# A change to a kernel

A Trainium2 kernel in Tile. Each change is traced through the code before it is run; then its result is given, and at the end why.

## The inputs

From the reference program:

~~~python
D_MODEL = 1024
BATCH = 1
SEQ = 512
DEPTH = 2
CHUNK = 128
N_MIXERS = 2
N_SGU_LAYERS = (DEPTH + 1) // 2
N_RET_LAYERS = DEPTH // 2
EPS = 1e-6
SGU_WIDTH = D_MODEL
SGU_GROUPS = 8
SGU_GROUP_DIM = SGU_WIDTH // SGU_GROUPS
RET_HEADS = 4
RET_QK_DIM = D_MODEL // RET_HEADS
RET_V_DIM = 2 * D_MODEL // RET_HEADS
RET_QK_WIDTH = RET_HEADS * RET_QK_DIM
RET_V_WIDTH = RET_HEADS * RET_V_DIM
RET_IN_WIDTH = 2 * RET_QK_WIDTH + 2 * RET_V_WIDTH
ROPE_BASE = 10000.0
FFN_HIDDEN = -(-8 * D_MODEL // (3 * 256)) * 256
kernel_name = "hybrid_sgu_retention_trunk"
_drawn_inputs = setup_inputs
def setup_inputs(seed: int = 0) -> dict:
    key = jax.random.key(seed)
    ks = jax.random.split(key, 16)
    f32 = jnp.float32
    def nrm(k, shape, scale):
        return jax.random.normal(k, shape, f32) * scale
    na, nb = N_SGU_LAYERS, N_RET_LAYERS
    x = jax.random.normal(ks[0], (BATCH, SEQ, D_MODEL), f32)
    positions = jnp.broadcast_to(jnp.arange(SEQ, dtype=jnp.int32), (BATCH, SEQ))
    return {
        "x": x,
        "positions": positions,
        "mix_norm_g": 1.0 + nrm(ks[1], (DEPTH, D_MODEL), 0.02),
        "ffn_norm_g": 1.0 + nrm(ks[2], (DEPTH, D_MODEL), 0.02),
        "final_norm_g": 1.0 + nrm(ks[3], (D_MODEL,), 0.02),
        "sgu_w_in": nrm(ks[4], (na, D_MODEL, 2 * SGU_WIDTH), D_MODEL ** -0.5),
        "sgu_w_s": nrm(ks[5], (na, SGU_GROUPS, CHUNK, CHUNK), CHUNK ** -0.5),
        "sgu_b_s": 1.0 + nrm(ks[6], (na, SGU_GROUPS, CHUNK), 0.02),
        "sgu_ln_g": 1.0 + nrm(ks[7], (na, SGU_WIDTH), 0.02),
        "sgu_ln_b": nrm(ks[8], (na, SGU_WIDTH), 0.02),
        "sgu_w_out": nrm(ks[9], (na, SGU_WIDTH, D_MODEL), SGU_WIDTH ** -0.5),
        "ret_w_in": nrm(ks[10], (nb, D_MODEL, RET_IN_WIDTH), D_MODEL ** -0.5),
        "ret_gn_g": 1.0 + nrm(ks[11], (nb, RET_V_WIDTH), 0.02),
        "ret_w_out": nrm(ks[12], (nb, RET_V_WIDTH, D_MODEL), RET_V_WIDTH ** -0.5),
        "ffn_w_gu": nrm(ks[13], (DEPTH, D_MODEL, 2 * FFN_HIDDEN), D_MODEL ** -0.5),
        "ffn_w_down": nrm(ks[14], (DEPTH, FFN_HIDDEN, D_MODEL), FFN_HIDDEN ** -0.5),
    }
def setup_inputs(seed=0):
    import zlib
    import numpy as np
    out = dict(_drawn_inputs(seed))
    spreads = {}
    factors = {'ffn_norm_g': 2.939,
     'final_norm_g': 3.003,
     'sgu_b_s': 3.881,
     'sgu_ln_g': 5.808,
     'sgu_ln_b': 6.458,
     'ret_gn_g': 7.015}
    for name, (base, spread) in spreads.items():
        noise = np.random.default_rng([zlib.crc32(name.encode()), seed]).standard_normal(out[name].shape)
        drawn = base * np.exp(spread * noise) if base else spread * noise
        out[name] = __import__('jax').numpy.asarray(drawn.astype(out[name].dtype))
    for name, factor in factors.items():
        out[name] = (out[name] * factor).astype(out[name].dtype)
    return out
~~~

## The kernel

This version passes the check below. Parts that the changes do not touch are left out, as marked.

~~~python
from contextlib import ExitStack
import concourse.bass as bass
import concourse.tile as tile
from concourse import mybir
from concourse.masks import make_identity
from concourse._compat import with_exitstack
F32 = mybir.dt.float32
F32R = mybir.dt.float32r
I32 = mybir.dt.int32
AF = mybir.ActivationFunctionType
ALU = mybir.AluOpType
PSUM = bass.MemoryType.PSUM
P = 128
T = 512
D = 1024
NC = T // P
KD = D // P
FF = 2816
KF = FF // P
HEADS = 4
GROUPS = 8
WAKE = 5
PREP = 5
FETCH = 8
ADD = 8
STEP = 3
LOAD = 3
HIGH = 6
SUM = 7
N_GEN = 38
N_TMP = 5
L6 = 0
L4 = 0
EPS = 1e-6
INV2PI = 0.15915494309189535
TWOPI = 6.283185307179586
def inv2pi_parts():
    parts, rest, bit = [], INV2PI_EXACT, 14
    for _ in range(5):
        whole = rest >> (EXACT_BITS - bit)
        parts.append(float(whole) * 2.0 ** -bit)
        rest -= whole << (EXACT_BITS - bit)
        bit += 12
    return parts
EXACT_BITS = 96
INV2PI_EXACT = 0x28BE60DB9391054A7F09D5F4
class Job:
    def __init__(self, run, steps=(), work=True):
        self.run, self.steps, self.work = run, list(steps), work
class Chain:
    going = []
    def __init__(self, *steps):
        self.steps = list(steps)
        self.step()
        Chain.going.append(self)
    def step(self):
        if self.steps:
            self.steps.pop(0)()
    def finish(self):
        while self.steps:
            self.step()
    @staticmethod
    def all_step():
        going, Chain.going = Chain.going, []
        for c in going:
            c.step()
        Chain.going = [c for c in going + Chain.going if c.steps]
def pipeline(jobs):
    weighted = [j for j in jobs if j.steps]
    leads = sorted({n for j in weighted for n, _ in j.steps})
    at = dict.fromkeys(leads, 0)
    done = 0
    for job in jobs:
        for n in leads if done else leads[::-1]:
            while at[n] < min(len(weighted), done + n):
                for m, step in weighted[at[n]].steps:
                    if m == n:
                        step()
                at[n] += 1
        if job.steps:
            done += 1
        if job.work:
            Chain.all_step()
        job.run()
@with_exitstack
def trunk(ctx, tc, x, positions, mix_g, ffn_g, fin_g, sgu_w_in, sgu_w_s, sgu_b_s, sgu_ln_g, sgu_ln_b,
          sgu_w_out, ret_w_in, ret_gn_g, ret_w_out, ffn_w_gu, ffn_w_down, invf, decay, out):
    nc = tc.nc
    const = ctx.enter_context(tc.tile_pool(name="const", bufs=1))
    xpool = ctx.enter_context(tc.tile_pool(name="xpool", bufs=1))
    gen = ctx.enter_context(tc.tile_pool(name="gen", bufs=N_GEN))
    xp = ctx.enter_context(tc.tile_pool(name="xp", bufs=2))
    tmp = ctx.enter_context(tc.tile_pool(name="tmp", bufs=N_TMP))
    small = ctx.enter_context(tc.tile_pool(name="small", bufs=2))
    psp = ctx.enter_context(tc.tile_pool(name="psp", bufs=1, space=PSUM))
    W2 = 2 * T
    H = T // 2
    def G(name, dtype=F32, shape=(P, 2, T)):
        return gen.tile(list(shape), dtype, tag="g", name=name)
    def XT(name, shape=(P, KD, T)):
        return xp.tile(list(shape), F32R, tag="x", name=name)
    def TMP(name):
        return tmp.tile([P, T], F32, tag="t", name=name)
    ps_free = [0, 1, 2, 3]
    ps_held = []
    def PS(name, shape=(P, 2, T)):
        s = ps_free.pop(0)
        t = psp.tile(list(shape), F32, tag=f"ps{s}", name=name)
        ps_held.append((t, s))
        return t
    def done(*tiles):
        for t in tiles:
            i = next(i for i, (u, _) in enumerate(ps_held) if u is t)
            ps_free.append(ps_held.pop(i)[1])
    def f32(t):
        return t.bitcast(F32)
    jobs = []
    def then(fn, work=False):
        jobs.append(Job(fn, work=work))
    late = []
    def late_one():
        if late:
            late.pop(0)()
    ident = const.tile([P, P], F32, name="ident")
    make_identity(nc, ident)
    ones = const.tile([P, P], F32, name="ones")
    nc.gpsimd.memset(ones, 1.0)
    eps = const.tile([P, 1], F32, name="eps")
    nc.gpsimd.memset(eps, EPS)
    onesr = const.tile([P, P], F32R, name="onesr")
    nc.vector.tensor_copy(onesr, ones)
    nc.scalar.activation(const.tile([P, 1], F32, name="first"), ones[:, 0:1], AF.Gelu_apprx_tanh)
    wake = PS("wake")
    for _ in range(WAKE):
        nc.tensor.matmul(wake[:, 0, 0:P], ones, ones, start=True, stop=True)
    done(wake)
    rows_in = {}
    def load_rows(queue, name, *srcs):
        n = sum(w.shape[0] * w.shape[1] for w in srcs) // P
        rows_in[name] = const.tile([n, P], F32, name=f"{name}_rows")
        r = 0
        for w in srcs:
            k = w.shape[0] * w.shape[1] // P
            queue.dma_start(rows_in[name][r:r + k], w.rearrange("l (m p) -> (l m) p", p=P))
            r += k
    def rows_to_cols(name):
        n = rows_in[name].shape[0]
        ps = PS(f"{name}_ps")
        nc.tensor.transpose(ps[:, 0, 0:n], rows_in[name], ident[0:n, 0:n])
        cols = const.tile([P, n], F32, name=f"{name}_cols")
        nc.vector.tensor_copy(cols, ps[:, 0, 0:n])
        done(ps)
        return lambda m: cols[:, m:m + 1]
    def fetch_tile(name, w, k0, nk, slices):
        wr = G(f"wr_{name}")
        c = 0
        for c0, n in slices:
            src = w[k0 * P:(k0 + nk) * P, c0:c0 + n].rearrange("(a p) n -> p a n", p=P)
            nc.sync.dma_start(wr[:, 0:nk, c:c + n], src)
            c += n
        return wr
    def halves(src, name, nk=2, cols=None):
        wh, wl = G(f"wh_{name}", F32R), G(f"wl_{name}", F32R)
        h, l, s = wh[:, 0:nk, :], wl[:, 0:nk, :], src[:, 0:nk, :]
        def high():
            if cols is None:
                nc.scalar.activation(h, s, AF.Copy)
            else:
                for a in range(nk):
                    nc.scalar.activation(h[:, a, :], s[:, a, :], AF.Copy, scale=cols[a])
        def low():
            if cols is None:
                nc.vector.tensor_tensor(l, s, f32(h), ALU.subtract)
            else:
                for a in range(nk):
                    nc.vector.scalar_tensor_tensor(l[:, a, :], s[:, a, :], cols[a], f32(h[:, a, :]), ALU.mult, ALU.subtract)
        return (wh, wl), high, low
    class Weights:
        def __init__(self, name, w, k0, slices, col_of=None):
            self.name, self.w, self.k0, self.slices = name, w, k0, slices
            self.cols = None if col_of is None else [col_of(k0 + a) for a in range(2)]
        def fetch(self):
            self.raw = fetch_tile(self.name, self.w, self.k0, 2, self.slices)
        def high(self):
            (self.h, self.l), high, self.low = halves(self.raw, self.name, 2, self.cols)
            high()
        def job(self, run):
            return Job(run, [(FETCH, self.fetch), (HIGH, self.high), (PREP, lambda: self.low())])
    def three(o, ah, al, bh, bl, start, stop):
        nc.tensor.matmul(o, ah, bh, start=start, stop=False, skip_group_check=True)
        nc.tensor.matmul(o, ah, bl, start=False, stop=False, skip_group_check=True)
        nc.tensor.matmul(o, al, bh, start=False, stop=stop, skip_group_check=True)
    xn = {}
    X = xpool.tile([P, NC, D], F32, name="X")
    def project_t(name, w, slices, evac, col_of=None, halves=False, mid=None):
        ws = [Weights(f"{name}_{kp}", w, 2 * kp, slices, col_of) for kp in range(KD // 2)]
        ps = []
        def run(kp, t0, t1):
            if not ps:
                ps.extend(PS(f"ps_{name}_{i}") for i in range(2))
            for m in range(4):
                o = ps[m // 2][:, m % 2, t0:t1]
                for a in range(2):
                    k = 2 * kp + a
                    sl = slice(m * P, (m + 1) * P)
                    first = k == 0 and (t1 == T)
                    three(o, ws[kp].h[:, a, sl], ws[kp].l[:, a, sl], xn["h"][:, k, t0:t1], xn["l"][:, k, t0:t1],
                          first, k == KD - 1)
        for kp in range(KD // 2):
            if halves:
                jobs.append(ws[kp].job(lambda kp=kp: run(kp, H, T)))
                if kp in (0, 2):
                    then(late_one)
            else:
                jobs.append(ws[kp].job(lambda kp=kp: run(kp, 0, T)))
            if mid and kp in mid:
                then(mid[kp])
        rest = []
        if halves:
            for kp in range(KD // 2):
                rest.append(Job(lambda kp=kp: run(kp, 0, H)))
                if mid and ("h", kp) in mid:
                    rest.append(Job(mid["h", kp], work=False))
        rest.append(Job(lambda: (evac(ps), done(*ps)), work=False))
        if not halves:
            jobs.extend(rest)
        return rest
    def project_n(name, w, slices, evac, col_of=None):
        ws = [Weights(f"{name}_{kp}", w, 2 * kp, slices, col_of) for kp in range(KD // 2)]
        ps = []
        def run(kp):
            if not ps:
                ps.extend(PS(f"ps_{name}_{i}") for i in range(2))
            for c in range(NC):
                natural_step(ps[c // 2][:, c % 2, :], c, kp, (ws[kp].h, ws[kp].l))
        for kp in range(KD // 2):
            jobs.append(ws[kp].job(lambda kp=kp: run(kp)))
        then(lambda: (evac(ps), done(*ps)))
    def natural_step(o, c, kp, w):
        wh, wl = w
        for a in range(2):
            k = 2 * kp + a
            sl = slice(c * P, (c + 1) * P)
            three(o, xn["h"][:, k, sl], xn["l"][:, k, sl], wh[:, a, :], wl[:, a, :], k == 0, k == KD - 1)
    ORDER = ("P1", "P7", "P6", "Q4", "P5", "P2", "P3")
    LATER = ("P1", "P7", "P6", "P2", "P5", "Q4", "P3")
    BLOCKS = {"P1": ("11",), "P7": ("22", "12"), "P6": ("22", "12", "11"), "Q4": ("22", "12", "11", "21"),
              "P5": ("12", "11"), "P2": ("21",), "P3": ("22",)}
    FROM = {"P6": "P7", "Q4": "P6"}
    def seven(name, w, groups, c1, c2, A, evac, mid=None, look=3, turned=False, order=ORDER, dma=(), onto=(),
              between=()):
        later = {"P6": L6, "Q4": L4} if "P6" in onto else {}
        steps = [(g, s, min(2, len(up) - s)) for g, (up, low) in enumerate(groups) for s in range(0, len(up), 2)]
        chain = {"P1": "X", "P7": "Y", "P6": "X", "Q4": "Y", "P5": "X", "P2": "Z", "P3": "X"}
        asks = [(p, g) for p in order for g in range(len(groups))]
        raw = {}
        parts = {}
        acc = {}
        def source(b, g, s, nk):
            k0 = groups[g][int(b[0]) - 1][s]
            c0 = (c1, c2)[int(b[1]) - 1]
            return w[k0 * P:(k0 + nk) * P, c0:c0 + T].rearrange("(a p) n -> p a n", p=P)
        def load(p, b, g, s, nk):
            raw[p, b, g, s] = G(f"wr_{name}_{p}{b}_{g}_{s}")
            nc.sync.dma_start(raw[p, b, g, s][:, 0:nk, :], source(b, g, s, nk))
        def add(p, b, g, s, nk):
            nc.gpsimd.dma_start(raw[p, 0, g, s][:, 0:nk, :], source(b, g, s, nk), accum_op=ALU.add)
        def fetch(p, g, s, nk):
            bs = BLOCKS[p]
            def first():
                load(p, bs[0], g, s, nk)
                raw[p, 0, g, s] = raw[p, bs[0], g, s]
            def second(b):
                return lambda: load(p, b, g, s, nk)
            if p in dma:
                n = len(bs) - 1
                return [(ADD + STEP * (n - 1) + LOAD, first)] + [
                    (ADD + STEP * (n - 1 - i), lambda b=b: add(p, b, g, s, nk)) for i, b in enumerate(bs[1:])]
            if p in FROM:
                return [(FETCH, second("21"))] if p == "Q4" and p not in onto else []
            if p == "P5":
                return [(FETCH, first)]
            return [(FETCH, first)] + [(FETCH, second(b)) for b in bs[1:]]
        def prepare(p, g, s, nk):
            lows = {}
            def plus(a, b):
                a, b = raw[a][:, 0:nk, :], raw[b][:, 0:nk, :]
                nc.vector.tensor_tensor(a, a, b, ALU.add)
            def total():
                if p in FROM:
                    raw[p, 0, g, s] = raw[FROM[p], 0, g, s]
                if p == "P7":
                    plus((p, 0, g, s), (p, "12", g, s))
                elif p == "P5":
                    plus((p, 0, g, s), ("P1", "11", g, s))
                elif p == "P6" and p not in onto:
                    plus((p, 0, g, s), ("P1", "11", g, s))
                elif p == "Q4" and p not in onto:
                    plus((p, 0, g, s), (p, "21", g, s))
            def high():
                parts[p, g, s], high_, lows[0] = halves(raw[p, 0, g, s], f"{name}_{p}_{g}_{s}", nk)
                high_()
            def low():
                lows[0]()
                for q in onto:
                    if FROM[q] == p:
                        add(p, BLOCKS[q][-1], g, s, nk)
            return ([] if p in dma else [(SUM, total)]) + [(HIGH, high), (PREP, low)]
        opens = ("P1", "P7", "P2")
        closes = ("Q4", "P2", "P3")
        chain = {"P1": "X", "P7": "Y", "P6": "X", "Q4": "Y", "P5": "X", "P2": "Z", "P3": "X"}
        def matmuls(p, g, s, nk, c):
            o = acc[chain[p]]
            ah, al = A(p, g)
            wh, wl = parts[p, g, s]
            cs = slice(c * P, (c + 1) * P)
            first = p in opens and (g, s) == steps[0][0:2]
            last = p in closes and (g, s, nk) == steps[-1]
            if not turned:
                for a in range(nk):
                    three(o[:, c, :], ah[:, s + a, cs], al[:, s + a, cs], wh[:, a, :], wl[:, a, :],
                          first and a == 0, last and a == nk - 1)
                return
            for m in (2 * c, 2 * c + 1):
                ms = slice(m * P, (m + 1) * P)
                for a in range(nk):
                    three(o[:, m, :], wh[:, a, ms], wl[:, a, ms], ah[:, s + a, :], al[:, s + a, :],
                          first and a == 0 and m == 2 * c, last and a == nk - 1)
        def run(i):
            p, (g, s, nk) = order[i // len(steps)], steps[i % len(steps)]
            if p in opens and i % len(steps) == 0:
                acc[chain[p]] = PS(f"{chain[p]}_{name}", (P, 4, H) if turned else (P, 2, T))
            if s == 0:
                j = asks.index((p, g))
                for q in asks[j:j + look]:
                    A(*q, ask=True)
            n = i % len(steps)
            if p != order[-1]:
                for c in range(2):
                    matmuls(p, g, s, nk, c)
                if n == len(steps) - 1:
                    evac(p, acc, None)
                    if p in closes:
                        done(acc[chain[p]])
            elif n < len(steps) - 2:
                for c in range(2):
                    matmuls(p, g, s, nk, c)
            elif n == len(steps) - 1:
                for c in range(2):
                    for st_ in steps[-2:]:
                        matmuls(p, *st_, c)
                    evac(p, acc, c)
                done(acc["X"])
            if mid and (p, n) in mid:
                mid[p, n]()
        for i in range(len(order) * len(steps)):
            p, st_ = order[i // len(steps)], steps[i % len(steps)]
            jobs.append(Job(lambda i=i: run(i), [(n - later.get(p, 0), step) for n, step in fetch(p, *st_) + prepare(p, *st_)]))
            if p == order[0] and i % len(steps) == len(steps) - 1:
                jobs.extend(between)
    def rows(k0, n):
        return [(list(range(k0, k0 + n // 2)), list(range(k0 + n // 2, k0 + n)))]
    def combos(name, quarter, sizes):
        made = {}
        sums = {}
        def new(n, g, dtype=F32):
            return G(f"{name}_{n}_{g}", dtype, (P, 4, H))[:, 0:sizes[g], :]
        def summed(n, g, a, b, op, dst=None):
            sums[n, g] = new(n, g) if dst is None else sums[dst, g]
            nc.vector.tensor_tensor(sums[n, g], a, b, op)
        def A(p, g, ask=False):
            if (p, g) not in made:
                sign = -1.0 if p in ("P5", "P3") else 1.0
                h, l = new(f"{p}h", g, F32R), new(f"{p}l", g, F32R)
                def src():
                    if p in ("P1", "Q4", "P2"):
                        return quarter(g, *{"P1": (0, 0), "Q4": (1, 1), "P2": (0, 1)}[p])
                    return sums[{"P7": "S3", "P6": "S2", "P5": "S1", "P3": "S2"}[p], g]
                def total():
                    if p == "P7":
                        summed("S3", g, quarter(g, 0, 0), quarter(g, 1, 0), ALU.subtract)
                    elif p == "P6":
                        summed("S1", g, quarter(g, 1, 0), quarter(g, 1, 1), ALU.subtract)
                        summed("S2", g, sums["S1", g], quarter(g, 0, 0), ALU.subtract)
                    elif p == "P3":
                        summed("S4", g, sums["S2", g], quarter(g, 0, 1), ALU.add, "S2")
                def high():
                    nc.scalar.activation(h, src(), AF.Copy, scale=sign)
                def low():
                    if sign == 1.0:
                        nc.vector.tensor_tensor(l, src(), f32(h), ALU.subtract)
                    else:
                        nc.vector.scalar_tensor_tensor(l, src(), sign, f32(h), ALU.mult, ALU.subtract)
                made[p, g] = Chain(*([total] if p in ("P7", "P6", "P3") else []), high, low), (h, l)
            chain, hl = made[p, g]
            if not ask:
                chain.finish()
            return hl
        return A
    def into_x(name, w, groups, A, ready=None, mid=None, look=3, halves=(0, 1)):
        norm = chunk_norm(name, ready) if ready else None
        def plus(i, j, ps, op, cs=(0, 1)):
            c0 = 2 * halves[i]
            q = X[:, c0 + cs[0]:c0 + cs[-1] + 1, j * T:(j + 1) * T]
            nc.vector.tensor_tensor(q, q, ps[:, cs[0]:cs[-1] + 1, :], op)
        def evac(p, acc, c):
            if p == "P1":
                t, q = G(f"s1_{name}"), X[:, 2 * halves[0]:2 * halves[0] + 2, 0:T]
                Chain(lambda: nc.scalar.activation(t, acc["X"], AF.Copy), lambda: nc.vector.tensor_tensor(q, q, t, ALU.add))
            elif p == "P7":
                plus(1, 1, acc["Y"], ALU.subtract)
            elif p == "P6":
                plus(1, 0, acc["X"], ALU.add)
            elif p == "Q4":
                plus(1, 0, acc["Y"], ALU.add)
                if norm:
                    norm(3, 0)
                    norm(2, 0)
            elif p == "P5" and norm:
                for k in (1, 0):
                    plus(1, 1, acc["X"], ALU.subtract, (k,))
                    norm(2 + k, 1)
            elif p == "P5":
                plus(1, 1, acc["X"], ALU.subtract)
            elif p == "P2":
                plus(0, 0, acc["Z"], ALU.add)
                if norm:
                    norm(0, 0)
                    norm(1, 0)
            elif norm:
                plus(0, 1, acc["X"], ALU.subtract, (c,))
                norm(c, 1)
            elif c == 1:
                plus(0, 1, acc["X"], ALU.subtract)
        mid = dict(mid or {})
        n = sum((len(up) + 1) // 2 for up, low in groups)
        if norm:
            for at in (("P2", n - 2), ("P2", n - 1)):
                mid[at] = late_one
        if n > 2:
            seven(name, w, groups, 0, T, A, evac, mid, look, dma=("P7",), onto=("P6", "Q4"))
        else:
            seven(name, w, groups, 0, T, A, evac, mid, look, order=LATER, dma=("P7", "P5"), onto=("Q4",))
    def last_rows(name, w, raws, ready, mid=None):
        where = [(r, a) for r, (get, ks) in enumerate(raws) for a in range(len(ks))]
        tiles = [k for get, ks in raws for k in ks]
        kt = len(where)
        hl = {}
        ps = {}
        def left(r, i):
            if (r, i) not in hl:
                get, ks = raws[r]
                h, l = (G(f"{name}_{q}{r}_{i}", F32R, (P, 4, H))[:, 0:len(ks), :] for q in "hl")
                src = get(i)[:, 0:len(ks), :]
                nc.scalar.activation(h, src, AF.Copy)
                nc.vector.tensor_tensor(l, src, f32(h), ALU.subtract)
                hl[r, i] = h, l
            return hl[r, i]
        ws = {(kp, j): Weights(f"{name}_{kp}_{j}", w, tiles[2 * kp], ((j * T, T),), None)
              for kp in range(kt // 2) for j in range(2)}
        def step(kp, j, c):
            if c not in ps:
                ps[c] = PS(f"ps_{name}_{c}")
            for a in range(2):
                k = 2 * kp + a
                r, i = where[k]
                h, l = left(r, c // 2)
                cs = slice((c % 2) * P, (c % 2 + 1) * P)
                wt = ws[kp, j]
                three(ps[c][:, j, :], h[:, i, cs], l[:, i, cs], wt.h[:, a, :], wt.l[:, a, :], k == 0, k == kt - 1)
        n_all = kt // 2 - 2
        for kp in range(n_all):
            for j in range(2):
                t = ws[kp, j]
                jobs.append(t.job(lambda kp=kp, j=j: [step(kp, j, c) for c in (3, 2, 1, 0)]))
                if mid and (kp, j) in mid:
                    then(mid[kp, j])
        norm = chunk_norm(name, ready)
        def chunk(c, kps, js):
            for j in js:
                for kp in kps:
                    step(kp, j, c)
        def add(c, j=None):
            if j is None:
                nc.vector.tensor_tensor(X[:, c, :], X[:, c, :], ps[c].rearrange("p j n -> p (j n)"), ALU.add)
            else:
                xj = X[:, c, j * T:(j + 1) * T]
                nc.vector.tensor_tensor(xj, xj, ps[c][:, j, :], ALU.add)
            if c > 0 or j == 1:
                done(ps[c])
            norm(c, j)
        def start(kp, j):
            left(where[2 * kp][0], 1)
            step(kp, j, 3)
            left(where[2 * kp][0], 0)
        ends = list(range(n_all, kt // 2))
        for j in range(2):
            for kp in ends:
                t = ws[kp, j]
                jobs.append(t.job(lambda kp=kp, j=j: start(kp, j)))
        then(lambda: add(3))
        for c in (2, 1, 0):
            then(lambda c=c: chunk(c, ends, (0,)), True)
            if c == 0:
                then(lambda: add(0, 0))
            if c < 2:
                then(late_one)
            then(lambda c=c: chunk(c, ends, (1,)), True)
            then(lambda c=c: add(c, 1 if c == 0 else None))
    def rsqrt_cols(src, n, scale, name):
        def new(q, bufs=2):
            return small.tile([P, n], F32, tag=f"{q}{n}", name=f"{q}_{name}", bufs=bufs)
        a = new("ra")
        nc.vector.tensor_scalar(a, src, scale, EPS, ALU.mult, ALU.add)
        i = small.tile([P, n], I32, tag=f"ri{n}", name=f"ri_{name}", bufs=2)
        nc.vector.tensor_scalar(i, a.bitcast(I32), 1, None, ALU.logical_shift_right)
        y = new("ry", 4)
        nc.vector.tensor_scalar(y.bitcast(I32), i, -1.0, float(0x5F3759DF), ALU.mult, ALU.add)
        for s in range(3):
            t, u, z = new("rt"), new("ru"), new("ry", 4)
            nc.vector.tensor_tensor(t, y, y, ALU.mult)
            nc.vector.scalar_tensor_tensor(u, t, -0.5, a, ALU.mult, ALU.mult)
            nc.vector.scalar_tensor_tensor(z, u, 1.5, y, ALU.add, ALU.mult)
            y = z
        return y
    def rows_of(cols, dst, name):
        ch = small.tile([P, NC], F32R, tag="ch", name=f"ch_{name}")
        nc.vector.tensor_copy(ch, cols)
        cl = small.tile([P, NC], F32R, tag="cl", name=f"cl_{name}")
        nc.vector.tensor_tensor(cl, cols, f32(ch), ALU.subtract)
        ps = PS(f"rp_{name}")
        for i, part in enumerate((ch, cl)):
            dg = tmp.tile([P, NC, P], F32R, tag="t", name=f"dg{i}_{name}")
            nc.vector.tensor_tensor(
                dg, ident[:, None, :].to_broadcast([P, NC, P]), f32(part)[:, :, None].to_broadcast([P, NC, P]), ALU.mult)
            nc.tensor.matmul(ps[:, 0, :], onesr, dg.rearrange("p c t -> p (c t)"), start=(i == 0), stop=(i == 1))
        nc.vector.tensor_copy(dst, ps[:, 0, :])
        done(ps)
    def gain_tile(name, g):
        t = G(name, F32, (P, D))
        nc.sync.dma_start(t, g.to_broadcast([P, D]))
        return t
    def chunk_norm(name, ready):
        ss = small.tile([P, NC], F32, tag="ss", name=f"ss_{name}")
        part = small.tile([P, 2 * NC], F32, tag="ss0", name=f"ss0_{name}")
        def norm(c, j=None):
            if j is None:
                sq = G(f"sq_{name}_{c}", F32, (P, D))
                nc.scalar.activation(sq, X[:, c, :], AF.Square, accum_out=ss[:, c:c + 1])
            else:
                sq = TMP(f"sq_{name}_{c}_{j}")
                both = part[:, 2 * c:2 * c + 2]
                nc.scalar.activation(sq, X[:, c, j * T:(j + 1) * T], AF.Square, accum_out=both[:, j:j + 1])
                if j == 0:
                    return
                nc.vector.tensor_tensor(ss[:, c:c + 1], both[:, 0:1], both[:, 1:2], ALU.add)
            ready(c, norm_factor(ss[:, c:c + 1], D, f"{name}_{c}"))
        return norm
    def norm_factor(ss, n, name):
        k = ss.shape[1]
        a, root, r, t, u, z = (small.tile([P, k], F32, tag=f"nf{k}{i}", name=f"nf{i}_{name}", bufs=4) for i in range(6))
        nc.scalar.activation(root, ss, AF.Sqrt, scale=1.0 / n, bias=eps)
        nc.vector.tensor_scalar(a, ss, 1.0 / n, EPS, ALU.mult, ALU.add)
        nc.vector.reciprocal(r, root)
        nc.vector.tensor_tensor(t, r, a, ALU.mult)
        nc.vector.tensor_tensor(t, t, r, ALU.mult)
        nc.vector.tensor_scalar(u, t, -0.5, 1.5, ALU.mult, ALU.add)
        nc.vector.tensor_tensor(z, u, r, ALU.mult)
        return z
    def turn(c, src, name):
        ps = PS(f"xT_{name}_{c}", (P, KD, P))
        for k in range(KD):
            nc.tensor.transpose(ps[:, k, :], src[:, k * P:(k + 1) * P], ident)
        if xn.get("name") != name:
            xn.update(name=name, h=XT(f"XH_{name}"), l=XT(f"XL_{name}"))
        cs = slice(c * P, (c + 1) * P)
        nc.scalar.activation(xn["h"][:, :, cs], ps, AF.Copy)
        nc.vector.tensor_tensor(xn["l"][:, :, cs], ps, f32(xn["h"][:, :, cs]), ALU.subtract)
        return ps
    def normed(name, g, more=None):
        gt = []
        def ready(c, r):
            if not gt:
                gt.append(gain_tile(f"g_{name}", g))
            xs = G(f"xs_{name}_{c}", F32, (P, D))
            nc.vector.scalar_tensor_tensor(xs, X[:, c, :], r, gt[0], ALU.mult, ALU.mult)
            def turn_late():
                with tc.high_priority():
                    ps = turn(c, xs, name)
                    if more is not None:
                        more(c, ps)
                done(ps)
            late.append(turn_late)
        return ready
    XR = {}
    def raw_copy(name):
        def copy(c, ps):
            if (name, c // 2) not in XR:
                XR[name, c // 2] = [G(f"xr_{name}_{c // 2}_{j}", F32, (P, 4, H)) for j in range(2)]
            cs = slice((c % 2) * P, (c % 2 + 1) * P)
            for j in range(2):
                nc.scalar.activation(XR[name, c // 2][j][:, :, cs], ps[:, 4 * j:4 * j + 4, :], AF.Copy)
        return copy
    def xA(name):
        made = {}
        def qr(i, j):
            return XR[name, 1 - i][j]
        s1 = []
        def A(p, g=0, ask=False):
            if p in ("P1", "P2", "Q4"):
                i, j = {"P1": (1, 0), "P2": (1, 1), "Q4": (0, 1)}[p]
                return tuple(xn[q][:, 4 * j:4 * j + 4, i * H:(i + 1) * H] for q in "hl")
            if p not in made:
                sign = -1.0 if p in ("P5", "P3") else 1.0
                h, l = (G(f"x{p}{q}_{name}", F32R, (P, 4, H)) for q in "hl")
                if p == "P6":
                    A("P5")
                elif p == "P3":
                    A("P6")
                s = G(f"x{p}_{name}", F32, (P, 4, H)) if p in ("P7", "P5") else s1[0]
                if p == "P5":
                    s1.append(s)
                def total():
                    a, b, op = {"P7": (qr(0, 0), qr(1, 0), ALU.subtract), "P5": (qr(1, 0), qr(1, 1), ALU.subtract),
                                "P6": (s, qr(0, 0), ALU.subtract), "P3": (s, qr(0, 1), ALU.add)}[p]
                    nc.vector.tensor_tensor(s, a, b, op)
                def high():
                    nc.scalar.activation(h, s, AF.Copy, scale=sign)
                def low():
                    nc.vector.scalar_tensor_tensor(l, s, sign, f32(h), ALU.mult, ALU.subtract)
                made[p] = Chain(total, high, low), (h, l)
            chain, hl = made[p]
            if not ask:
                chain.finish()
            return hl
        return A
    fin = []
    def finish(c, r):
        if not fin:
            fin.append(gain_tile("g_fin", fin_g[None, :]))
        for j in range(2):
            js = slice(j * T, (j + 1) * T)
            o = TMP(f"o{c}_{j}")
            nc.vector.scalar_tensor_tensor(o, X[:, c, js], r, fin[0][:, js], ALU.mult, ALU.mult)
            nc.sync.dma_start(out[c * P:(c + 1) * P, js], o)
    ss2 = small.tile([P, NC], F32, tag="ss2", name="ss2", bufs=1)
    w_in = sgu_w_in[0]
    def load_x(c):
        for j in range(2):
            nc.sync.dma_start(X[:, c, j * T:(j + 1) * T], x[c * P:(c + 1) * P, j * T:(j + 1) * T])
    def square_in(c):
        sq = G(f"xq{c}", F32, (P, D))
        if c == 0:
            nc.vector.scalar_tensor_tensor(sq, X[:, c, :], 1.0, X[:, c, :], ALU.mult, ALU.mult, accum_out=ss2[:, c:c + 1])
        else:
            nc.scalar.activation(sq, X[:, c, :], AF.Square, accum_out=ss2[:, c:c + 1])
# ... lines 657 to 675 left out
        for kp in range(i + 1):
# ... lines 677 to 682 left out
    st = [small.tile([P, 2, nc.vector.BN_STATS_DIM], F32, tag=f"bn{c}", name=f"bn{c}", bufs=1) for c in range(NC)]
    def activate_v(j, ps):
        for i in range(2):
            v[i][j] = G(f"v{i}_{j}")
            for a in range(2):
                c = 2 * i + a
                nc.scalar.activation(v[i][j][:, a, :], ps[i][:, a, :], AF.Gelu_apprx_tanh, scale=rc[:, c:c + 1])
                nc.vector.bn_stats(st[c][:, j, :], v[i][j][:, a, :])
    then(lambda: (activate_v(0, vps), done(*vps)))
    cos_t = [None]
    sin_t = [None]
    CS = const.tile([P, 2, T], F32, name="CS")
    def rotary_tables():
        pos = tmp.tile([P, T], I32, tag="t", name="pos")
        nc.sync.dma_start(pos, positions.to_broadcast([P, T]))
        inv = const.tile([P, 1], F32, name="inv")
# ... lines 699 to 710 left out
        def frac(t, o):
            n_terms[0] += 1
            n = tmp.tile([P, T], I32, tag="t", name=f"turn{n_terms[0]}")
            nc.vector.tensor_copy(n, t)
            nc.vector.tensor_tensor(o, t, n, ALU.subtract)
            return o
        def times(t, part, plus=None):
            n_terms[0] += 1
            o = TMP(f"turns{n_terms[0]}")
            if plus is None:
                nc.vector.tensor_scalar(o, t, part, None, ALU.mult)
            else:
                nc.vector.scalar_tensor_tensor(o, t, part, plus, ALU.mult, ALU.add)
            return o
# ... lines 725 to 744 left out
    def gn_col(m):
        return gain_col(m)
    def lng_col(g):
        return gain_col(16 + g)
    def lnb_col(g):
        return gain_col(24 + g)
# ... lines 751 to 755 left out
    R = G("R0")[:, 0, :]
    def prepare_mix():
        ps = PS("wsT", (P, GROUPS, P))
        for g in range(GROUPS):
            nc.tensor.transpose(ps[:, g, :], wsn[:, g, :], ident)
        nc.vector.tensor_copy(wst, ps)
        done(ps)
        nc.gpsimd.affine_select(
            out=wst, in_=wst, compare_op=ALU.is_ge, fill=0.0, base=0,
            pattern=[[0, GROUPS], [1, P]], channel_multiplier=-1)
    def prepare_bias():
        ps = PS("rowsum", (P, GROUPS, P))
        for j in range(2):
            nc.tensor.matmul(ps[:, 4 * j:4 * j + 4, :], ones, wst[:, 4 * j:4 * j + 4, :], start=True, stop=True)
        for g in range(GROUPS):
            nc.vector.scalar_tensor_tensor(add_b[:, g, :], ps[:, g, :], lnb_col(g), add_b[:, g, :], ALU.mult, ALU.add)
        done(ps)
    def normalize_v():
        mv = small.tile([P, NC, 2], F32, tag="mv", name="mv", bufs=1)
        for c in range(NC):
            nc.vector.bn_aggr(mv[:, c, :], st[c].rearrange("p j s -> p (j s)"))
        rs = rsqrt_cols(mv[:, :, 1], NC, 1.0, "ln")
        for j in range(2):
            for c in range(NC):
                vc = v[c // 2][j][:, c % 2, :]
                nc.vector.tensor_scalar(vc, vc, mv[:, c, 0:1], rs[:, c:c + 1], ALU.subtract, ALU.mult)
    def after_v1(ps):
        rows_of(rc, R, "n0")
        activate_v(1, ps)
        normalize_v()
        prepare_mix()
    rotary = rotary_tables()
    def turn_tables():
        next(rotary, None)
# ... lines 790 to 792 left out
    def gate_u(j, ps):
        yq[j] = [G(f"y{j}_{i}", F32, (P, 4, H)) for i in range(2)]
        for i in range(4):
            g = 4 * j + i
            t = TMP(f"ur{g}")
            nc.vector.tensor_tensor(t, ps[i // 2][:, i % 2, :], R, ALU.mult)
            u = TMP(f"u{g}")
            nc.scalar.activation(u, t, AF.Gelu_apprx_tanh)
            for h in range(2):
                hs = slice(h * H, (h + 1) * H)
                nc.vector.tensor_tensor(yq[j][h][:, i, :], u[:, hs], mx[g // 2][:, g % 2, hs], ALU.mult)
# ... lines 804 to 823 left out
    def feed_forward(l, ready):
# ... lines 825 to 829 left out
        def hidden(u, i):
            gates[u].finish()
            return hq[u][i]
        xparts = xA(f"f{l}")
        def first_evac(ps):
            sl = G(f"silu{l}_l")
            nc.scalar.activation(sl, ps[0], AF.Silu)
            e = G(f"hf{l}")
            nc.vector.tensor_tensor(e, sl, ps[1], ALU.mult)
            first.append(e)
        def gather():
            he.extend([[G(f"he{l}_{a}_{i}", F32, (P, 4, H)) for i in range(2)] for a in range(2)])
            for a in range(2):
                for i in range(2):
                    nc.scalar.activation(he[a][i][:, 2, :], first[0][:, a, i * H:(i + 1) * H], AF.Copy)
        def unit(u, mid=None, between=()):
            st_ = {}
            def copy(key, src):
                st_[key] = G(f"{key}_{l}_{u}", F32, (P, 4, H))
                nc.scalar.activation(st_[key], src, AF.Copy)
            def product(i, r, g, parts):
                for ms, part in parts:
                    dst = he[part][i][:, 0:2, :] if u == 4 else hq[u][i][:, ms, :]
                    nc.vector.scalar_tensor_tensor(dst, r[:, ms, :], -1.0, g[:, ms, :], ALU.mult, ALU.mult)
            def evac(p, acc, c):
# ... lines 855 to 871 left out
                elif p == "P3":
                    product(1, acc["X"], st_["s1"], [(slice(2 * c, 2 * c + 2), c)])
            seven(f"gu{l}_{u}", w, rows(0, KD), u * T, FF + u * T, xparts, evac, mid, turned=True, order=LATER, dma=("P7",), onto=("Q4",),
                  between=between)
        t = [list(range(4 * u, 4 * u + 4)) for u in range(5)]
        A = [combos(f"h{l}_0", lambda g, i, j: hidden(j, 1 - i), (4,)),
             combos(f"h{l}_1", lambda g, i, j: he[j][i][:, 0:3, :] if g else hidden(2 + j, i), (4, 3))]
        rest = project_t(f"gl{l}", w, ((20 * P, 2 * P), (FF + 20 * P, 2 * P)), first_evac, halves=True,
                  mid={("h", 0): lambda: xparts("P5", ask=True), ("h", 1): lambda: xparts("P7", ask=True), ("h", 2): lambda: xparts("P6", ask=True),
                       ("h", 3): lambda: xparts("P3", ask=True)})
        unit(0, between=rest)
        unit(1, {("P2", 1): lambda: A[0]("P1", 0, ask=True), ("P5", 0): lambda: A[0]("P7", 0, ask=True), ("P3", 1): lambda: A[0]("P6", 0, ask=True)})
        into_x(f"dn{l}_0", ffn_w_down[l], [(t[0], t[1])], A[0], halves=(1, 0))
        unit(2, {**{(p, 0): turn_tables for p in LATER}, ("P3", 1): turn_tables} if l == 0 else None)
        unit(3)
        unit(4, {("P2", 1): lambda: A[1]("P1", 0, ask=True), ("P5", 0): lambda: A[1]("P7", 0, ask=True), ("P3", 1): lambda: A[1]("P6", 0, ask=True)})
        into_x(f"dn{l}_1", ffn_w_down[l], [(t[2], t[3]), ([16, 17, 20], [18, 19, 21])], A[1], ready, look=5)
    feed_forward(0, normed("r", mix_g[1:2], raw_copy("r")))
    xparts = xA("r")
    rw = ret_w_in[0]
    zq = [[None, None] for _ in range(HEADS)]
    def rotate(ps, name):
        cb = CS[:, 0:1, :].to_broadcast([P, 2, T])
        sb = CS[:, 1:2, :].to_broadcast([P, 2, T])
        tc_, ts_ = G(f"tc_{name}"), G(f"ts_{name}")
        nc.vector.tensor_tensor(tc_, ps, cb, ALU.mult)
        nc.vector.tensor_tensor(ts_, ps, sb, ALU.mult)
        def rest():
            nc.vector.tensor_tensor(tc_[:, 0, :], tc_[:, 0, :], ts_[:, 1, :], ALU.subtract)
            nc.vector.tensor_tensor(tc_[:, 1, :], tc_[:, 1, :], ts_[:, 0, :], ALU.add)
        h, l = G(f"{name}h", F32R), G(f"{name}l", F32R)
        return (h, l), (rest, lambda: nc.scalar.activation(h, tc_, AF.Copy),
                        lambda: nc.vector.tensor_tensor(l, tc_, f32(h), ALU.subtract))
    OFF = (0, 512, 0, 896)
    def head(hd):
        st_ = {}
        ready = []
        def after_qk(ps):
            dec = TMP(f"dec{hd}")
            nc.sync.dma_start(dec, decay[hd])
            q, k = rotate(ps[0], f"q{hd}"), rotate(ps[1], f"k{hd}")
            st_["qk"] = [dec, q, k]
        def rotated(i):
            hl, steps = st_["qk"][1 + i]
            st_["qk"][1 + i] = hl, Chain(*steps)
        def ready_to_score():
            st_["s"] = [(G(f"{n}{hd}", F32R, (P, W2)), const.tile([P, H], F32R, tag=n, name=f"{n}2_{hd}")) for n in ("sh", "sl")]
# ... lines 919 to 965 left out
        def values():
# ... lines 967 to 969 left out
            ss = small.tile([P, NC], F32, tag="oss", name=f"oss{hd}")
# ... lines 971 to 987 left out
        def turn_z():
            for i in (1, 0):
                zq[hd][i] = G(f"z{hd}_{i}", F32, (P, 4, H))
                ps = PS(f"zT{hd}_{i}", (P, 4, H))
                for m in range(4):
                    for a in range(2):
                        nc.tensor.transpose(ps[:, m, a * P:(a + 1) * P], st_["g", i][:, a, m * P:(m + 1) * P], ident)
                for m in range(4):
                    nc.scalar.activation(zq[hd][i][:, m, :], ps[:, m, :], AF.Copy, scale=gn_col(4 * hd + m))
                done(ps)
        def first(mid):
            return project_t(f"qk{hd}", rw, ((hd * 256, 256), (D + hd * 256, 256)), after_qk, halves=(hd == 0), mid=mid)
        def second(mid=None, between=()):
            seven(f"vg{hd}", rw, rows(0, KD), 2 * D + hd * T, 4 * D + hd * T, xparts, evac,
                  {("P7", 0) if hd == 0 else ("P1", 1): lambda: rotated(0), ("P7", 1): lambda: rotated(1),
                   ("P2", 1): lambda: (ready_to_score(), scores(0), scores(1)),
                   ("P5", 1): lambda: (scores(2), scores(3)), **(mid or {})}, order=LATER, dma=("P7", "P5"), onto=("Q4",),
                  between=between)
            if hd < 3:
                then(values)
        return first, second, turn_z, values
    outA = combos("z", lambda g, i, j: zq[2 * g + j][i], (4, 4))
# ... lines 1010 to 1021 left out
    feed_forward(1, finish)
    pipeline(jobs)
_INS = ["x", "positions", "mix_norm_g", "ffn_norm_g", "final_norm_g", "sgu_w_in", "sgu_w_s", "sgu_b_s", "sgu_ln_g",
        "sgu_ln_b", "sgu_w_out", "ret_w_in", "ret_gn_g", "ret_w_out", "ffn_w_gu", "ffn_w_down"]
def _constants():
    import numpy as np
    half = 128
    invf = (1.0 / (10000.0 ** (np.arange(half) / half))).astype(np.float32).reshape(half, 1)
    log_gamma = np.log1p(-(2.0 ** (-5.0 - np.arange(HEADS)))).astype(np.float32).astype(np.float64)
    diff = (np.arange(T)[None, :] - np.arange(P)[:, None]).astype(np.float64)
    table = np.where(diff >= 0, np.exp(log_gamma[:, None, None] * np.maximum(diff, 0.0)), 0.0) / 16.0
    return {"invf": invf, "decay": table.astype(np.float32)}
def kernel(**inputs):
# ... lines 1035 to 1042 left out
    args = [nc.dram_tensor(n, a.shape, mybir.dt.from_np(a.dtype), kind="ExternalInput").ap() for n, a in arrays.items()]
    args.append(nc.dram_tensor("out_0", (T, D), F32, kind="ExternalOutput").ap())
# ... lines 1045 to 1049 left out
~~~

## The check

Each version is built for the chip and then run in the instruction-level simulator with its race detector on. The run must end, and the outputs must be finite and agree with the reference within bounds. A version can fail by a data race, a semaphore race, a deadlock, NaN or inf, wrong values, a read of memory that it has not written, or a refusal by the build. The simulator fills memory that was never written with NaN and refuses most reads of bytes that still belong to an earlier tile. Tile gives a tile its slot at its first write; tiles of one tag take their slots in the order in which the code first writes them, while other ready work may be reordered; a deadlock over slots is found when the kernel is built. The race detector takes semaphore waits and drains, with what follows from them, as order. Queue order serves between TensorE's matmuls and transposes, except in the row-tile case below; on another engine it does not order a compute instruction's write after an earlier compute instruction's read, whatever the distance. It also counts as data races, when nothing orders them, two engines on one PSUM bank and 32-partition quadrant, reads included; two matmuls from different row tiles of one tiling mode into one bank and quadrant; and two Pool instructions in which different Q7 cores both read or both write the same 16 partitions, the cores being counted from each operand's start partition. A wait on an engine's compute instruction covers its earlier compute instructions. Most reads of SBUF or PSUM bytes last written under another tensor's name are refused, padding included.

## Change 1, to the kernel above

~~~diff
--- before.py
+++ after.py
@@ -31,6 +31,7 @@
 N_TMP = 5
 L6 = 0
 L4 = 0
+KP0 = 1
 EPS = 1e-6
 INV2PI = 0.15915494309189535
 TWOPI = 6.283185307179586
@@ -209,7 +210,7 @@
         for kp in range(KD // 2):
             if halves:
                 jobs.append(ws[kp].job(lambda kp=kp: run(kp, H, T)))
-                if kp in (0, 2):
+                if kp == KP0:
                     then(late_one)
             else:
                 jobs.append(ws[kp].job(lambda kp=kp: run(kp, 0, T)))
@@ -332,7 +333,7 @@
                 acc[chain[p]] = PS(f"{chain[p]}_{name}", (P, 4, H) if turned else (P, 2, T))
             if s == 0:
                 j = asks.index((p, g))
-                for q in asks[j:j + look]:
+                for q in asks[j:j + (1 if between and i == 0 else look)]:
                     A(*q, ask=True)
             n = i % len(steps)
             if p != order[-1]:
@@ -356,8 +357,11 @@
         for i in range(len(order) * len(steps)):
             p, st_ = order[i // len(steps)], steps[i % len(steps)]
             jobs.append(Job(lambda i=i: run(i), [(n - later.get(p, 0), step) for n, step in fetch(p, *st_) + prepare(p, *st_)]))
-            if p == order[0] and i % len(steps) == len(steps) - 1:
-                jobs.extend(between)
+            if between and p == order[0]:
+                if i == 0:
+                    then(late_one)
+                if i == len(steps) - 1:
+                    jobs.extend(between)
     def rows(k0, n):
         return [(list(range(k0, k0 + n // 2)), list(range(k0 + n // 2, k0 + n)))]
     def combos(name, quarter, sizes):
~~~

### Trace

1. Diff hunks.
   - `KP0 = 1` is a Python constant.
   - In `project_t` with `halves`, one `late_one` after kp 1 replaces those after kp 0 and 2. It touches one `ps` tag, `xn`, the XR tiles (tag g) and one `xs` tile.
   - In `seven`, the first job asks for 1 combination instead of `look` when `between` is non-empty.
   - In `seven`, with `between`, a `late_one` job follows job 0, and `between` still follows the last step of `order[0]`.

2. Is the number of turns kept? In `into_x`, P5 appends chunks 3 and 2 to `late`, popped at P2 steps n-2 and n-1, and P3 appends 0 and 1. The old code popped 0 after kp 0 and 1 after kp 2. The new one pops 0 after kp 1 and 1 after P1 job 0. In `last_rows` the order is 3, 2, 1, 0, with 3 and 2 popped inside, so 1 and 0 remain. Two pops again empty the list.

3. Does anything read chunk 0 or 1 of `xn` before the second turn? `run(kp, H, T)` reads columns 256:512, chunks 2 and 3. `rows(0, KD)` gives steps (0,0,2) and (0,2,2). P1 in `xA` maps to `(1, 0)`, columns H to 2H, again chunks 2 and 3. The job order becomes P1 step 0, `late_one`, P1 step 1, `rest`. The first read of columns 0:256 is `run(0, 0, H)` in `rest`, after both turns in code.

4. Do the combinations read XR too early? `A("P7", ask=True)` builds a `Chain` whose constructor emits `total` at once, reading `qr(1, 0) = XR[name, 0][0]`, which covers chunks 0 and 1. With look 3, job 0 would have asked P7 and P6 with chunk 1's half unwritten (chunk 0's after `last_rows`). The new slice is `asks[0:1]`, only P1, which reads `xn` directly. Job 1 has s = 2, so it asks nothing. The case closes on the third hunk.

5. Next asks in `feed_forward`: the `("h", 0)` job asks P5, `("h", 1)` P7, `("h", 2)` P6, `("h", 3)` P3. All sit in `rest`, after the turn. P5 puts its tile into `s1`; P6 calls `A("P5")`, finishing h and l before `total` overwrites `s`; P3 calls `A("P6")` likewise. Job 2 then asks P7, P6 and P2, already made or direct. The new creation order keeps the in-place reuse sound.

6. PSUM. Four tags of 4 KiB, two banks each. At the new `late_one`, `project_t` holds two tiles and `acc["X"]` a third. `turn` pops the fourth, (P, 8, 128) F32 = 4 KiB, and `done(ps)` returns it. Y opens only at P7, after `rest` has returned two. `ps_free.pop(0)` never meets an empty list on this path, and the turn's banks are apart from the open accumulations, so its transposes clear none of their written bits. The Trainium skill limits that clearing to the written bank and quadrants.

7. Could the 38 slots of tag g run out? `xs` of the last chunk lives longer, across kp 3 and P1 job 0: one slot more. XR[.,0] starts at kp 1 rather than kp 0. At P1 job 0 the old code began P7 (s, h, l), P5 (s, h, l) and P6 (h, l), eight tiles; these move into `rest`, where `rest` jobs carry no weight steps and so prefetch nothing. The long-lived `xs` is thus outweighed at the old peak, and each moved tile ends at its old consumer. The slot release of `xs` needs only the transposes, which need the PSUM slot of an already finished tile, so no circular wait is seen.

8. Does the retention head take the same route? The job assembly in 1010 to 1021 is left out. For hd 0, `rotated(0)` is keyed `("P7", 0)` instead of `("P1", 1)`, which requires `after_qk`, the end of `rest`, between P1 and P7; hence `between` is passed. Whether its `mid` for `first` asks a combination at an integer kp is unseen. Other heads may pass `between`; there `late` is empty and `late_one` does nothing, while later asks or `finish` still build the combinations.

9. Engines and operands are unchanged: transposes into PSUM, ScalarE and VectorE reading it, no new instruction kind. `high_priority` shifts scheduling, but the RAW edges from the copies to `total` and the matmuls are recorded, since writes precede reads in code.

10. Weighing: the riskiest access is `total` reading XR[name, 0] near the delayed turn, closed by `(1 if between and i == 0 else look)`. The remaining doubt is the unseen head assembly. The forecast is a pass.

Verdict before the run: it passes the check (chance of passing: 90 in 100).

### Result

The version passed the check.

## Why change 1 passed

A near version read memory that it had not written, or went out of bounds:

~~~text
RuntimeError: Attempt to read data for sbuf tensor xr_f0_0_0_1411 (id: 239) accessed memory that's potentially conflicting with
  - xs_f0_3_1179 (line 100, id: 205)
~~~

From that version to this one:

~~~diff
--- before.py
+++ after.py
@@ -334,5 +334,5 @@
             if s == 0:
                 j = asks.index((p, g))
-                for q in asks[j:j + look]:
+                for q in asks[j:j + (1 if between and i == 0 else look)]:
                     A(*q, ask=True)
             n = i % len(steps)
~~~

The easiest place to break is the half-written raw copy. `raw_copy` fills `XR[name, 0][j]` one chunk at a time, and the second late turn now sits behind job 0 of `seven` (`if i == 0: then(late_one)`). With `order=LATER` and one group, the old slice `asks[j:j + look]` makes job 0 ask P1, P7 and P6. P1 takes slices of `xn`. P7 builds a `Chain`, whose constructor emits `total` at once, with operands `qr(0, 0)` and `qr(1, 0)`, the latter being `XR[name, 0][0]`, read whole.

The near version differs only in that slice. Its message names exactly this tile, `xr_f0_0_0_1411`, whose unwritten part still held bytes of `xs_f0_3_1179`, an earlier tile of the same tag `g`. `(1 if between and i == 0 else look)` leaves job 0 asking P1 only. Job 1 has `s == 2` and asks nothing, and in `feed_forward` the combinations are first built in `rest` (`("h", 0)` asks P5), after both turns. The matmuls before the second turn read only columns H to T of `xn`, chunks 2 and 3.

The deciding rule, that for most reads a tile's bytes must be written under its own name before they are read, comes from the check and the message.

On a chip. No chip run of this version is shown, and a pass in the simulator leaves that open.

The trace in hindsight. The forecast was right. Step 4 decided it, and the near run confirms its account of job 0 asking P7 and P6 too early. Step 7 is false in "`rest` jobs carry no weight steps and so prefetch nothing": `pipeline` runs its lead loop before every job, and `done += 1` follows that loop, so the first unweighted job after a weighted one issues the next prefetches. The first `rest` job does so, as do the `late_one` jobs; only later `rest` jobs issue none. The eight tiles counted there are correct. The pass settles the slot doubt of step 7, whose total was never formed. It also settles step 8, which rested on the left-out head assembly, for this build and simulator run.

To carry over. When a turn that fills part of a shared tile is moved later, check every ask-ahead that emits its first step at construction, and confirm that none reads the whole tile before the last part is written.
